# A change to a kernel

A Trainium2 kernel in raw Bass. Each change is traced through the code before it is run; then its result is given, and at the end why.

## The inputs

From the reference program:

~~~python
D_MODEL = 1024
BATCH = 1
SEQ = 256
DEPTH = 1
MIX_WIDTH = 256
CONV_K = 3
GMLP_GROUPS = 4
GMLP_CHUNK = 128
HEAD_DIM = 64
SB_HEADS = MIX_WIDTH // HEAD_DIM
FOX_HEADS = MIX_WIDTH // HEAD_DIM
Q_BLOCK = 128
N_BRANCH = 4
FFN_HIDDEN = -(-8 * D_MODEL // (3 * 256)) * 256
EPS = 1e-6
IN_SPLIT_SIZES = (MIX_WIDTH, MIX_WIDTH, MIX_WIDTH, 2 * MIX_WIDTH, MIX_WIDTH, MIX_WIDTH, MIX_WIDTH,
                  MIX_WIDTH, MIX_WIDTH, MIX_WIDTH, FOX_HEADS, N_BRANCH * D_MODEL)
N_IN = sum(IN_SPLIT_SIZES)
GRID_W = 64
CTX_LEN = 256
N_HEADS = 8
HEAD_DIM_2 = D_MODEL // 16
QK_W = N_HEADS * 2 * HEAD_DIM_2
V_W = N_HEADS * 2 * HEAD_DIM_2
ATTN_SCALE = HEAD_DIM_2 ** -0.5
ROT_FREQS = HEAD_DIM_2 // 4
ROPE_BASE = 10000.0
LAMBDA_STD = 0.1
F_GROUPS = 4
F_GROUP_DIM = D_MODEL // 8
F_W = F_GROUPS * F_GROUP_DIM
Q_OFF = 0
K_OFF = Q_OFF + QK_W
V_OFF = K_OFF + QK_W
F_OFF = V_OFF + V_W
GA_OFF = F_OFF + F_W
GF_OFF = GA_OFF + D_MODEL
PROJ_W = GF_OFF + D_MODEL
N_GROUPS = 4
def setup_inputs(seed=0):
    out = dict(first_inputs(seed))
    for name, value in second_inputs(seed + 1).items():
        if name != "x":
            out[name + "_2"] = value
    return out
def setup_inputs(seed=0):
    import zlib
    import numpy as np
    out = dict(_drawn_inputs(seed))
    spreads = {}
    factors = {'gmlp_ln_g': 5.027,
     'gmlp_ln_b': 8.0,
     'fox_q_norm_g': 7.164,
     'fox_k_norm_g': 6.886,
     'b_mod_2': 3.91,
     'norm1_g_2': 8.0,
     'norm2_g_2': 7.775,
     'lam_q1_2': 64.0,
     'lam_k1_2': 64.0,
     'lam_q2_2': 6.037,
     'lam_k2_2': 5.57,
     'subln_g_2': 8.0,
     'b_router_group_2': 8.0,
     'b_router_expert_2': 8.0,
     'final_g_2': 8.15}
    for name, (base, spread) in spreads.items():
        noise = np.random.default_rng([zlib.crc32(name.encode()), seed]).standard_normal(out[name].shape)
        drawn = base * np.exp(spread * noise) if base else spread * noise
        out[name] = __import__('jax').numpy.asarray(drawn.astype(out[name].dtype))
    for name, factor in factors.items():
        out[name] = (out[name] * factor).astype(out[name].dtype)
    return out
~~~

## The kernel

This version passes the check below. Parts that the changes do not touch are left out, as marked.

~~~python
from contextlib import ExitStack
import numpy as np
import concourse.bass as bass
from concourse import mybir
F32 = mybir.dt.float32
F32R = mybir.dt.float32r
ALU = mybir.AluOpType
ACT = mybir.ActivationFunctionType
AX = mybir.AxisListType
P = 128
D = 1024
SEQ = 256
KT = D // P
TT = SEQ // P
MIX = 256
FFN = 2816
FT_TILES = FFN // P
FFN_GROUPS = -(-FFN // 512)
HEADS1 = 4
HD = 64
# ... lines 21 to 30 left out
COL = 512
# ... lines 32 to 39 left out
Q_OFF, K_OFF, V_OFF, F_OFF, GA_OFF, GF_OFF = 0, 1024, 2048, 3072, 3584, 4608
def shape_tables():
# ... lines 42 to 51 left out
    turn = np.zeros((P, P))
# ... lines 53 to 77 left out
    at, start = {}, 0
    for name, a in parts.items():
        at[name] = (start, a.shape[1])
# ... lines 81 to 89 left out
def plan_chunks(a):
    def cols(w, start, n=COL):
        return w[:, start:start + n].rearrange("(k p) n -> p k n", p=P)
    w_in, w_ffn, w_in2, w_mod = a["w_in"][0], a["w_ffn_in"][0], a["w_in_2"][0], a["w_mod_2"][0]
    out = [("in", cols(w_in, s, min(COL, GATE_RAW - s))) for s in W_IN_STARTS]
# ... lines 95 to 115 stand in the diff
    out.append(("mod_g1", cols(w_mod, 2 * D)))
    out += [("ao", cols(a["w_attn_out_2"][0], COL * h)) for h in range(2)]
    out.append(("mod_g1", cols(w_mod, 2 * D + COL)))
    out += [("out2", cols(a["w_out_2"][0], COL * h)) for h in range(2)]
    out += [("mod_g2", cols(w_mod, 5 * D + COL * h)) for h in range(2)]
    return out
def plan_late(a):
    gate, up, down = (a[f"w_exp_{n}_2"][0] for n in ("gate", "up", "down"))
# ... lines 124 to 137 left out
    for c, (name, src) in enumerate(chunks):
# ... lines 139 to 162 left out
def block_pair_kernel(nc, a, out):
    chunks = plan_chunks(a)
    pieces, units, units_of = plan_units(chunks)
    index = {}
# ... lines 167 to 171 left out
    ctx = ExitStack()
    with ctx:
        def sb(name, shape, dt=F32):
            return ctx.enter_context(nc.sbuf_tensor(name, shape, dt))
        sems = {}
        def sem(name):
            if name not in sems:
                sems[name] = ctx.enter_context(nc.semaphore(name))
            return sems[name]
# ... lines 181 to 197 left out
        modT = sb("modT", [P, 4, KT, 2])
        silu_c = sb("silu_c", [P, KT, 2])
# ... lines 200 to 203 left out
        PM = ctx.enter_context(nc.psum_tensor("mix_ps", [P, 4, 512], F32))
        def at(start, *dims):
            n = int(np.prod(dims))
            v = arena[:, start:start + n]
            if len(dims) == 1:
                return v
            names = "abcd"[:len(dims)]
            return v.rearrange(f"p ({' '.join(names)}) -> p {' '.join(names)}", **dict(zip(names, dims)))
# ... lines 212 to 218 left out
        def feat(name, j=0):
            s, _ = ROWS[name]
            return feat_cols[:, s + j:s + j + 1]
# ... lines 222 to 224 left out
        ident = tab("ident")
# ... lines 226 to 230 left out
        FQK = at(10248, TT, 512)
# ... lines 232 to 238 left out
        lamv = at(18968, 4, HD)
        XN = at(11800, TT, D)
# ... lines 241 to 247 stand in the diff
        KTT = at(2048, KT, 2 * SEQ)
        V2 = at(6144, 4, D)
        SG2 = at(10240, TT, 2 * D)
        O = at(14336, TT, D)
        FN = at(14336, TT, COL)
        DT = at(15360, 2, 512)
        PP = at(16384, 2, 2, 512)
# ... lines 255 to 263 stand in the diff
        Y = at(2048, TT, D)
        XN3 = at(4096, TT, D)
        G2 = at(6144, D)
        JUNK3 = at(0, D)
# ... lines 268 to 283 left out
        place = acts[:, 0:8192].rearrange("p (r h k q) -> p r h k q", r=2, h=2, k=KT)
        four = acts[:, 8192:10240].rearrange("p (h k q) -> p h k q", h=2, k=4)
        def hidden_at(r):
            return acts[:, 4096 * r:4096 * (r + 1)].rearrange("p (b h k q) -> p b h k q", b=2, h=2, k=4)
# ... lines 288 to 306 left out
        def part(w, u):
# ... lines 308 to 325 left out
        def down_made_wait(eng, e):
            eng.wait_ge(late_used, late_at["down", e, 1] + 1)
        def landed_wait(eng, i):
            eng.wait_ge(landed[i % RING], 16 * (i // RING + 1))
        def after(u, n=3):
# ... lines 331 to 333 left out
        def make_hi(act, u):
# ... lines 335 to 338 left out
            nc.scalar.activation(part(w_hi, u), raw_unit(u), ACT.Copy).then_inc(hi_made, 1)
        def make_lo(eng, u):
            unit = units[u]
            eng.wait_ge(hi_made, unit["split"] + 1)
# ... lines 343 to 359 stand in the diff
            eng.wait_ge(made[p % 2], 2 * (p // 2) + 1 + bank)
        def pair_free_wait(eng, p):
            if p >= 2:
                eng.wait_ge(freed[p % 2], 2 * (p // 2))
        def bank(p, b):
            return PG[:, 2 * (p % 2) + b, :]
# ... lines 366 to 368 left out
        DOWN, TURNED = PG[:, 2 * second_pair, :], PG[:, 2 * second_pair + 1, :]
        def gathered_to(g, q):
# ... lines 371 to 380 stand in the diff
            def of_step(p):
                return made[p % 2], 2 * (p // 2) + 2
            name = chunks[i][0]
            c = index[name].index(i)
            if name.startswith("mod"):
                p = mod_step(c) if name == "mod_T" else step["y"] + 2 + 3 * c if name == "mod_g1" else step[name] + c
# ... lines 387 to 393 stand in the diff
        def unit_done(u):
            unit = units[u]
# ... lines 396 to 401 left out
        def whole_chunk(half, k=KT):
# ... lines 403 to 405 left out
        def _(sp):
# ... lines 407 to 416 left out
            for i, q in enumerate(pieces):
# ... lines 418 to 423 left out
                src = chunks[q["chunk"]][1][:, q["k0"]:q["k0"] + q["ks"], :]
# ... lines 425 to 444 left out
                    sp.dma_start(whole_chunk(0), expert_weights["gate", e]).then_inc(sem("rest_in"), 16)
                    sp.dma_start(whole_chunk(1), expert_weights["up", e]).then_inc(sem("rest_in"), 16)
                    sp.wait_ge(sem("rest_up"), i + 1)
                    sp.dma_start(whole_chunk(0, 4), expert_weights["down", e]).then_inc(sem("rest_in"), 16)
# ... lines 449 to 453 left out
        def _(pool):
            def load(dst, src, name, n=16):
                pool.dma_start(dst, src).then_inc(sem(name), n)
# ... lines 457 to 461 left out
            def norm_roots(name):
                for t in range(TT):
                    j = 2 * NORM[name] + t
                    root(rs[:, j:j + 1])
# ... lines 466 to 482 left out
            def lo_up_to(u):
                while at_unit[0] <= u:
                    if units[at_unit[0]]["maker"] == "pool":
                        make_lo(pool, at_unit[0])
                    at_unit[0] += 1
            def end_of(name, c=-1):
# ... lines 489 to 502 stand in the diff
            root(ds[:, 32:48])
            pool.wait_ge(sem("heads_rows"), HEADS2 * TT)
            load(BM[:, 0, :], a["b_mod_2"][:, 2 * D:3 * D].partition_broadcast(P), "late_in")
            load(BM[:, 1, :], a["b_mod_2"][:, 5 * D:6 * D].partition_broadcast(P), "late_in")
# ... lines 507 to 510 left out
            lo_up_to(end_of("out2"))
            norm_roots("x4")
            lo_up_to(len(units) - 1)
            norm_roots("last")
# ... lines 515 to 529 stand in the diff
                pe.wait_ge(cols_dve, 2 * TURN[name] + 1)
                second_half.append(2 * TURN[name] + 2)
            def product(c, outs, first=True, final=True, after_unit=()):
                for n, u in enumerate(units_of[c]):
                    product_unit(u, outs, first, final)
                    if n < len(after_unit):
                        after_unit[n]()
            def product_unit(u, outs, first, final):
                unit = units[u]
                if second_half and unit["k0"] + unit["ks"] > 4 and chunks[unit["chunk"]][0] != "fo":
                    pe.wait_ge(cols_dve, max(second_half))
# ... lines 541 to 562 left out
            def tokens(r, t, k0=0, src=None):
                v = place[:, r] if src is None else src
                return lambda h, k: v[:, h, k0 + k, t * P:(t + 1) * P]
            def rows(p, x_of, n=COL):
                return [(bank(p, t)[:, 0:n], "rows", x_of(t), slice(0, n), True, (made[p % 2], 1)) for t in range(TT)]
            def four_cols(p, r, tiles=4):
                return [(bank(p, m // 2)[:, m % 2 * SEQ:(m % 2 + 1) * SEQ], "cols", lambda h, k: place[:, r, h, k, :],
                         slice(m * P, (m + 1) * P), m % 2 == 0,
                         (made[p % 2], m % 2 * (2 if tiles == 2 else 1))) for m in range(tiles)]
# ... lines 572 to 600 left out
            def stick_scores():
# ... lines 602 to 607 left out
            def fox_turn():
# ... lines 609 to 615 left out
            def stick_sums():
                pe.wait_ge(sem("stick_l"), 1)
                pe.wait_ge(sem("fox_T"), 1)
# ... lines 619 to 629 left out
            def stick_out_and_spatial():
# ... lines 631 to 640 left out
            def fox_scores():
# ... lines 642 to 663 left out
            def fox_probs_turn():
                pe.wait_ge(sem("fox_p"), 1)
                for hd in range(HEADS1):
                    for b in range(3):
                        last = nc.tensor.transpose(PM[:, hd, b * P:(b + 1) * P], T2[:, hd, b * P:(b + 1) * P], ident)
                last.then_inc(sem("fox_p_turned"), 1)
# ... lines 670 to 683 stand in the diff
                    unit = units[u]
# ... lines 685 to 690 stand in the diff
                    for t in range(TT):
                        for k in range(2):
                            xh, xl = (place[:, 1, h, 2 * n + k, t * P:(t + 1) * P] for h in range(2))
                            mm(bank(p, t), xh, hi[:, k, :], start=(k == 0), stop=False)
# ... lines 695 to 705 stand in the diff
                    landed_wait(pe, q)
                return lambda k: raw(held[k // 4])[:, k % 4, :]
# ... lines 708 to 712 left out
            def modulation_rows(c):
                p = mod_step(c)
                pair_free_wait(pe, p)
                strips(p, SILU_B, whole(index["mod_T"][c]), range(KT)).then_inc(made[p % 2], 1)
            def modulation_cols(c):
                p = mod_step(c)
                pe.wait_ge(sem("mod_row"), c + 1)
# ... lines 720 to 753 stand in the diff
                product(index["q"][c], four_cols(step["q"] + c, 1))
            def rope_products(j):
                pe.wait_ge(sem("rope_raw"), j + 1)
                if j >= 2:
                    pe.wait_ge(sem("rope_done"), j - 1)
                mm(PM[:, j % 2, :], tab("turn"), RAW[:, j % 2, :, :], start=True, stop=True).then_inc(sem("rope_rot"), 1)
            def pieces_between(j):
                return [lambda: rope_products(j), lambda: rope_products(j + 1)]
# ... lines 762 to 780 stand in the diff
            pe.wait_ge(sem("rope_done"), 8)
            dft = tab("dft_tok", TT, 512)
# ... lines 783 to 867 left out
            for half in range(2):
                pair_free_wait(pe, step["out2"] + half)
                product(index["out2"][half], rows(step["out2"] + half, lambda t: tokens(1, t)),
                        after_unit=[lambda: mod_spread("mod_g1", 1)] if half == 0 else ())
# ... lines 872 to 1002 left out
        def _(act):
            A = nc.scalar.activation
            chain = [0]
            def link(ins):
                chain[0] += 1
                ins.then_inc(sem("act_chain"), 1)
                act.wait_ge(sem("act_chain"), chain[0])
            at_unit = [0]
            def hi_up_to(u):
                while at_unit[0] <= min(u, len(units) - 1):
                    if units[at_unit[0]]["maker"]:
                        make_hi(act, at_unit[0])
                    at_unit[0] += 1
            def hi_for(name, c=-1):
                hi_up_to(after(units_of[index[name][c]][-1]))
            def take(p, b, out, fn=ACT.Copy, src=None, **kw):
                pair_wait(act, p, b)
                A(out, bank(p, b) if src is None else src, fn, **kw).then_inc(freed[p % 2], 1)
            def norm_squares(name, src, junk):
                j = NORM[name]
                for t in range(TT):
                    A(junk, src[:, t, :], ACT.Square, accum_out=ss[:, 2 * j + t:2 * j + t + 1]).then_inc(squares, 1)
                    act.wait_ge(squares, 2 * j + t + 1)
            def cols(name, r, full, scale=None, shift=None):
                j = TURN[name]
# ... lines 1028 to 1034 stand in the diff
                        kw["scale"] = scale(k)
                    if shift is not None:
# ... lines 1037 to 1042 stand in the diff
                    A(place[:, r, 0, 4:KT, :], full[:, 4:KT, :], ACT.Copy).then_inc(cols_act, 1)
            act.dma_start(x[:, :, :], a["x"][0].rearrange("(t p) d -> p t d", p=P)).then_inc(sem("x_in"), 16)
# ... lines 1045 to 1055 left out
            pair_wait(act, p + 1, 1)
            A(U, bank(p + 1, 1), ACT.Gelu_apprx_tanh).then_inc(freed[(p + 1) % 2], 1)
            hi_for("in", 2)
            pair_wait(act, p + 2, 0)
# ... lines 1060 to 1083 left out
            def stick_softplus():
# ... lines 1085 to 1088 left out
            def fox_T():
                act.wait_ge(sem("fox_turned"), 1)
                link(A(FT[:, 0:2, :], PM[:, 0, :], ACT.Copy))
                A(FT[:, 2:4, :], PM[:, 1, :], ACT.Copy).then_inc(sem("fox_T"), 1)
            def fox_log():
# ... lines 1094 to 1098 left out
            def stick_exp():
                act.wait_ge(sem("stick_logw"), 1)
                A(T1, T1, ACT.Exp).then_inc(sem("stick_w"), 1)
            def fox_exp():
                act.wait_ge(sem("fox_max"), 1)
                for hd in range(HEADS1):
                    for t in range(TT):
                        s = PM[:, hd, 0:P] if t == 0 else PM[:, hd, P:384]
# ... lines 1107 to 1144 stand in the diff
                    pair_wait(act, p, b)
                    A(SILU[:, c % 2, 2 * b:2 * b + 2, :], bank(p, b), ACT.Silu).then_inc(sem("silu_done"), 1)
# ... lines 1147 to 1195 stand in the diff
            for t in range(TT):
                pair_wait(act, p, t)
                A(FN[:, t, :], bank(p, t), ACT.Copy).then_inc(sem("four_rows"), 1)
                act.wait_ge(sem("four_rows"), t + 1)
                act.nop().then_inc(freed[p % 2], 1)
            for g in range(4):
# ... lines 1202 to 1204 left out
                A(DT[:, g % 2, :], PM[:, g % 2, :], ACT.Copy).then_inc(sem("four_A"), 1)
            N = HEADS2 * TT
            def head_rows(m):
                hd, t = m // TT, m % TT
                act.wait_ge(sem("heads_made"), m + 1)
                A(O[:, t, hd * P:(hd + 1) * P], head_slot(m), ACT.Copy).then_inc(sem("heads_rows"), 1)
# ... lines 1211 to 1249 left out
            def gathered(g, q):
                n = 4 * g + q
                act.wait_ge(sem("gathered"), n + 1)
                for i in range(2):
                    k = 2 * q + i
                    A(XF[:, g % 2, k, :], gathered_to(g, q)[:, i * GROUP_SLOTS:(i + 1) * GROUP_SLOTS], ACT.Identity,
                      scale=modT[:, 3, k, 0:1], bias=modT[:, 2, k, 0:1]).then_inc(sem("xf_ready"), 1)
# ... lines 1257 to 1286 left out
        def _(dve):
            V_ = nc.vector
            chain = [0]
            def link(ins):
                chain[0] += 1
                ins.then_inc(sem("vec_chain"), 1)
                dve.wait_ge(sem("vec_chain"), chain[0])
# ... lines 1294 to 1298 left out
            def norm_rows(name, src, dst, g_turn):
                j = NORM[name]
                for t in range(TT):
                    s, r = ss[:, 2 * j + t:2 * j + t + 1], rs[:, 2 * j + t:2 * j + t + 1]
                    dve.wait_ge(squares, 2 * j + t + 1)
                    inv_sqrt(V_.tensor_scalar(r, s, 1.0 / D, EPS, ALU.mult, ALU.add))
                    ins = V_.tensor_scalar(dst[:, t, :], src[:, t, :], r, None, ALU.mult)
                    if g_turn:
                        ins.then_inc(rows_ready, 1)
                    else:
                        link(ins)
            at_unit = [0]
            def lo_up_to(u):
                while at_unit[0] <= min(u, len(units) - 1):
                    if units[at_unit[0]]["maker"] == "dve":
                        make_lo(dve, at_unit[0])
                    at_unit[0] += 1
            def lo_for(name, c=-1):
                lo_up_to(after(units_of[index[name][c]][-1]))
            def split(dst_hi, dst_lo, src, last_sem):
                link(V_.tensor_copy(dst_hi, src))
                V_.tensor_tensor(dst_lo, src, dst_hi, ALU.subtract).then_inc(sem(last_sem), 1)
            def cols(name, r, full, scale=None, shift=None):
                j = TURN[name]
# ... lines 1323 to 1329 stand in the diff
                        ins = V_.tensor_scalar(full[:, k, :], src, scale(k), None, ALU.mult)
                    else:
                        ins = V_.tensor_scalar(full[:, k, :], src, scale(k), shift(k), ALU.mult, ALU.add)
                if r is None:
# ... lines 1334 to 1339 stand in the diff
                V_.tensor_tensor(place[:, r, 1, 4:KT, :], full[:, 4:KT, :], place[:, r, 0, 4:KT, :], ALU.subtract).then_inc(cols_dve, 1)
            def modulation(c):
                p = mod_step(c)
                part, half = c // 2, c % 2
                pair_wait(dve, p, 1)
                b0 = (0, 1, 3, 4)[part] * 8 + 4 * half
                dst = modT[:, part, 4 * half:4 * half + 4, :]
                V_.tensor_tensor(dst, bank(p, 1)[:, 0:8].rearrange("p (m c) -> p m c", c=2),
                                 feats("b_mod_2", b0, 4).unsqueeze(2).to_broadcast([P, 4, 2]), ALU.add).then_inc(freed[p % 2], 2)
                dve.wait_ge(freed[p % 2], 2 * (p // 2 + 1))
                if c in (3, 7):
                    g = "norm1_g_2" if c == 3 else "norm2_g_2"
                    V_.scalar_tensor_tensor(modT[:, part, :, :], modT[:, part, :, :], 1.0,
                                            feats(g, 0, 8).unsqueeze(2).to_broadcast([P, KT, 2]), ALU.add, ALU.mult).then_inc(sem("mod_cols"), 1)
# ... lines 1354 to 1394 left out
            heads = FQK.rearrange("p t (h d) -> p t h d", d=HD)
# ... lines 1396 to 1445 left out
            dve.wait_ge(sem("branch_T"), 3)
            V_.nop().then_inc(sem("stick_o_read"), 1)
# ... lines 1448 to 1459 left out
            V_.tensor_tensor(T2[:, :, P:384], T2[:, :, P:384], fs[:, 36:40].unsqueeze(2).to_broadcast([P, 4, 2 * P]), ALU.mult).then_inc(sem("fox_p"), 1)
            dve.wait_ge(sem("fox_p_turned"), 1)
# ... lines 1462 to 1467 stand in the diff
                    for t in range(TT):
                        pair_wait(dve, p, t)
                        if (half, n, t) == (0, 0, 0):
                            dve.wait_ge(freed[(step["gate"] + 7) % 2], 2 * ((step["gate"] + 7) // 2 + 1))
                            dve.wait_ge(freed[(step["gate"] + 6) % 2], 2 * ((step["gate"] + 6) // 2 + 1))
                        g = sg(2 * n + half, t)
                        m = XN[:, t, half * COL:(half + 1) * COL]
                        if n == 0:
                            V_.tensor_tensor(m, g, bank(p, t), ALU.mult).then_inc(freed[p % 2], 1)
                        else:
                            tmp = TMP[:, t, :]
                            V_.tensor_tensor(tmp, g, bank(p, t), ALU.mult).then_inc(freed[p % 2], 1)
                            dve.wait_ge(freed[p % 2], 2 * (p // 2) + t + 1)
                            ins = V_.tensor_tensor(m, m, tmp, ALU.add)
                            if half == 1 and n == 3:
                                ins.then_inc(rows_ready, 1)
# ... lines 1484 to 1505 stand in the diff
                    V_.tensor_tensor(buf[:, 2 * b:2 * b + 2, :], buf[:, 2 * b:2 * b + 2, :],
                                     bank(p, b).rearrange("p (j q) -> p j q", j=2), ALU.mult).then_inc(freed[p % 2], 1 if tiles == 4 else 2)
                dve.wait_ge(freed[p % 2], 2 * (p // 2 + 1))
                split(dst[:, 0, 0:tiles, :], dst[:, 1, 0:tiles, :], buf[:, 0:tiles, :], done)
            for c in range(FFN_GROUPS):
                lo_for("ffn_u", c)
# ... lines 1512 to 1525 stand in the diff
                V_.tensor_reduce(ds[:, j:j + 1], lamv[:, 2 * j, :], AX.X, ALU.add).then_inc(sem("lam_sums"), 1)
            dve.wait_ge(sem("lam_exp"), 1)
# ... lines 1528 to 1530 left out
            link(V_.tensor_scalar(feat("subln_g_2"), feat("subln_g_2"), 0.8, None, ALU.mult))
            dve.wait_ge(sem("ffn_made"), FFN_GROUPS)
            for t in range(TT):
# ... lines 1534 to 1544 stand in the diff
                raw, rot = RAW[:, j % 2, :, :], ROT[:, j % 2, :, :]
                dve.wait_ge(sem("rope_raw"), j + 1)
# ... lines 1547 to 1550 left out
                V_.tensor_tensor(dst, dst, rot, ALU.add).then_inc(sem("rope_done"), 1)
                dve.wait_ge(sem("rope_done"), j + 1)
            V_.nop().then_inc(sem("kv_ready"), 4)
# ... lines 1554 to 1739 left out
            with dve.If(again == 1):
# ... lines 1741 to 1751 left out
                for i in range(TT * NEXP):
# ... lines 1753 to 1758 left out
                    gate = late_gates[:, t, e:e + 1]
# ... lines 1760 to 1801 left out
~~~

## The check

Each version is built for the chip and then run in the instruction-level simulator with its race detector on. The run must end, and the outputs must be finite and agree with the reference within bounds. A version can fail by a data race, a semaphore race, a deadlock, NaN or inf, wrong values, a read of memory that it has not written, or a refusal by the build. The simulator fills memory that was never written with NaN and refuses most reads of bytes that still belong to an earlier tile.

## Change 1, to the kernel above

~~~diff
--- before.py
+++ after.py
@@ -95,21 +95,25 @@
     out += [("gate", cols(w_in, GATE_RAW + COL * i)) for i in range(8)]
     wb = a["w_branch"][0].rearrange("n c d -> (n c) d")
     out += [("branch", cols(wb, COL * h)) for h in range(2)]
-    out += [("out1", cols(a["w_out"][0], COL * h)) for h in range(2)]
+    mod = [("mod_T", cols(w_mod, D * part + COL * h)) for part in (0, 1, 3, 4) for h in range(2)]
+    out1 = [("out1", cols(a["w_out"][0], COL * h)) for h in range(2)]
+    out += [mod[0], mod[1], out1[0], mod[2], mod[3], out1[1]]
+    out += [("kc", cols(w_in2, K_OFF + COL * i)) for i in range(2)]
     wo = a["w_ffn_out"][0]
     def ffn(kind, i):
         n = min(COL, FFN - COL * i)
         if kind == "ffn_o":
             return kind, wo[COL * i:COL * i + n, :].rearrange("(k p) n -> p k n", p=P)
         return kind, cols(w_ffn, COL * i + (FFN if kind == "ffn_u" else 0), n)
-    mod = [("mod_T", cols(w_mod, D * part + COL * h)) for part in (0, 1, 3, 4) for h in range(2)]
-    out += mod[0:2]
     out.append(ffn("ffn_g", 0))
     for i in range(FFN_GROUPS):
         out.append(ffn("ffn_u", i))
         if i + 1 < FFN_GROUPS:
             out.append(ffn("ffn_g", i + 1))
-        out += [ffn("ffn_o", i), mod[i + 2]]
+        out.append(ffn("ffn_o", i))
+        if i < 4:
+            out.append(mod[i + 4])
+    out += [("vc", cols(w_in2, V_OFF + COL * i)) for i in range(2)]
     for name, start, n in (("q", Q_OFF, 2), ("k", K_OFF, 2), ("v", V_OFF, 2), ("f", F_OFF, 1), ("g2", GA_OFF, 4)):
         out += [(name, cols(w_in2, start + COL * i)) for i in range(n)]
     out.append(("fo", a["w_four_out_2"][0].rearrange("(k p) n -> p k n", p=P)))
@@ -241,7 +245,8 @@
         JUNK = at(14872, D)
         TMP = at(14872, TT, COL)
         TF = at(0, KT, SEQ)
-        SILU = at(2048, 2, 4, SEQ)
+        SILU = at(9472, 2, 4, SEQ)
+        TF_C = at(16384, KT, SEQ)
         def sg(c, t):
             return at(c * 1024 + t * COL if c < 6 else (17944, 16408)[c - 6] + t * COL, COL)
         QT = at(0, KT, SEQ)
@@ -255,9 +260,9 @@
         RAW = at(16384, 2, 2, SEQ)
         ROT = at(17408, 2, 2, SEQ)
         AA = at(18432, 2, 512)
-        CTX = at(14336, TT, D)
-        JUNK_CTX, X3_ROWS = at(11800, D), at(12288, TT, D)
-        XN2, JUNK2 = at(16384, TT, D), at(18432, D)
+        CTX = at(6144, TT, D)
+        JUNK_CTX, X3_ROWS = at(10248, D), at(12288, TT, D)
+        JUNK2 = at(18432, D)
         MODROWS, SILU_B = at(8192, 2, COL), at(9216, KT, 32)
         SILU_E, SPREAD, MODROW = at(0, KT, 32), at(256, P), at(384, COL)
         G1 = at(1024, D)
@@ -343,17 +348,19 @@
             eng.tensor_tensor(part(w_lo, u), raw_unit(u), part(w_hi, u), ALU.subtract).then_inc(lo_made[unit["maker"]], 1)
         step = {}
         n_steps = 0
-        for name, n in (("in", 6), ("gate", 8), ("branch", 8), ("out1", 2), ("ffn", 20),
-                        ("q", 2), ("k", 4), ("v", 4), ("f", 1), ("g2", 4),
+        for name, n in (("in", 6), ("gate", 8), ("branch", 8), ("mod_a", 2), ("out1a", 1), ("mod_b", 2),
+                        ("out1b", 1), ("kc", 2), ("ffn", 16), ("ctx2", 2), ("vc", 2), ("q", 2), ("k", 2), ("v", 2), ("f", 1), ("g2", 4),
                         ("y", 6), ("out2", 2), ("mod_g2", 2)):
             step[name] = n_steps
             n_steps += n
         def mod_step(c):
-            return step["ffn"] + (c if c < 2 else 5 + 3 * (c - 2) if c < 7 else 19)
+            return step["mod_a"] + c if c < 2 else step["mod_b"] + c - 2 if c < 4 else step["ffn"] + 3 * (c - 3)
+        def out1_step(half):
+            return step["out1b"] if half else step["out1a"]
         def gate_step(c):
-            return step["ffn"] + (2 if c == 0 else 1 + 3 * c)
+            return step["ffn"] + (0 if c == 0 else 3 * c - 1)
         def up_step(c):
-            return step["ffn"] + 3 + 3 * c
+            return step["ffn"] + (15 if c == FFN_GROUPS - 1 else 1 + 3 * c)
         made = [sem("pair0_made"), sem("pair1_made")]
         freed = [sem("pair0_freed"), sem("pair1_freed")]
         def pair_wait(eng, p, bank):
@@ -371,10 +378,14 @@
             return PM[:, q, :] if g == 0 else DOWN
         def head_slot(n):
             return PM[:, 3, n % 2 * P:(n % 2 + 1) * P]
-        TURN = {"x1": 0, "merged": 1, "x2": 2, "ctx": 3, "x3": 4, "heads": 5, "y2": 6, "x4": 7}
+        TURN = {"x1": 0, "merged": 1, "ctx": 2, "x2": 3, "ctx2": 4, "x3": 5, "heads": 6, "y2": 7, "x4": 8}
+        def turned_to(name, k):
+            if name == "ctx2":
+                return bank(step["ctx2"] + k // 4, k % 4 // 2)[:, k % 2 * SEQ:(k % 2 + 1) * SEQ]
+            return PM[:, k // 2, k % 2 * SEQ:(k % 2 + 1) * SEQ]
         rows_ready, turned = sem("rows_ready"), sem("turned")
         cols_dve, cols_act = sem("cols_by_vector"), sem("cols_by_scalar")
-        NORM = {"x1": 0, "x2": 1, "ctx": 2, "x3": 3, "x4": 4, "last": 5}
+        NORM = {"x1": 0, "ctx": 1, "x2": 2, "x3": 3, "x4": 4, "last": 5}
         squares = sem("squares")
         block = ctx.enter_context(nc.Block())
         def last_product(i):
@@ -387,7 +398,7 @@
                 return made[p % 2], 2 * (p // 2) + 1
             if name == "ffn_o":
                 return sem("ffn_made"), c + 1
-            steps = {"branch": step["branch"] + 4 * c + 3, "k": step["k"] + 2 * c + 1, "v": step["v"] + 2 * c + 1,
+            steps = {"branch": step["branch"] + 4 * c + 3, "out1": out1_step(c),
                      "fo": step["y"] + 1, "ao": step["y"] + 3 + c}
             of = {"ffn_g": gate_step, "ffn_u": up_step}
             return of_step(of[name](c) if name in of else steps[name] if name in steps else step[name] + c)
@@ -489,14 +500,16 @@
                 return units_of[index[name][c]][-1]
             lo_up_to(end_of("in", 2) + 3)
             root(gm[:, 2:4])
-            lo_up_to(end_of("in", 4) + 3)
+            lo_up_to(end_of("in", 5))
             root(fs[:, 40:56])
-            lo_up_to(end_of("out1"))
+            lo_up_to(end_of("gate", 6))
+            pool.wait_ge(sem("branch_T"), 2)
+            load(CTX, a["ctx_2"][0].rearrange("(t p) d -> p t d", p=P), "ctx_in")
+            lo_up_to(end_of("out1", 0))
+            norm_roots("ctx")
+            lo_up_to(end_of("kc", 0))
             norm_roots("x2")
-            pool.wait_ge(squares, 2 * NORM["x2"] + 2)
-            load(CTX, a["ctx_2"][0].rearrange("(t p) d -> p t d", p=P), "ctx_in")
-            norm_roots("ctx")
-            lo_up_to(units_of[index["q"][0]][-1])
+            lo_up_to(end_of("vc", 0))
             norm_roots("x3")
             lo_up_to(end_of("g2"))
             lo_up_to(end_of("fo"))
@@ -515,15 +528,13 @@
         @block.tensor
         def _(pe):
             mm = nc.tensor.matmul
-            def bank_of(j, k):
-                return PM[:, k // 2, (k % 2) * SEQ:(k % 2 + 1) * SEQ]
-            def turn(name, src):
+            def turn(name, src, groups=range(4)):
                 j = TURN[name]
                 pe.wait_ge(rows_ready, TT * (j + 1))
-                for b in range(4):
+                for b in groups:
                     for k in (2 * b, 2 * b + 1):
                         for t in range(TT):
-                            last = nc.tensor.transpose(bank_of(j, k)[:, t * P:(t + 1) * P], src[:, t, k * P:(k + 1) * P], ident)
+                            last = nc.tensor.transpose(turned_to(name, k)[:, t * P:(t + 1) * P], src[:, t, k * P:(k + 1) * P], ident)
                     last.then_inc(turned, 1)
             second_half = []
             def cols_ready(name):
@@ -670,14 +681,13 @@
             def fox_out():
                 pe.wait_ge(sem("fox_pT"), 1)
                 weigh(T3, FV, PM[:, 0, :], "fox_o")
-            between = {0: stick_scores, 1: fox_turn, 2: stick_sums, 3: stick_out_and_spatial,
-                       4: fox_scores, 5: fox_probs_turn, 6: fox_out}
+            between = {0: stick_scores, 1: fox_turn, 3: stick_sums, 4: stick_out_and_spatial,
+                       5: fox_scores, 6: fox_probs_turn, 7: fox_out}
             for c in range(8):
                 pair_free_wait(pe, step["gate"] + c)
                 product(index["gate"][c], rows(step["gate"] + c, lambda t: tokens(0, t)))
                 if c in between:
                     between[c]()
-            pe.wait_ge(sem("branch_T"), 4)
             for half in range(2):
                 c = index["branch"][half]
                 for u in units_of[c]:
@@ -685,6 +695,7 @@
                     n = unit["k0"] // 2
                     p = step["branch"] + 4 * half + n
                     pair_free_wait(pe, p)
+                    pe.wait_ge(sem("branch_T"), n + 1)
                     pe.wait_ge(hi_made, unit["split"] + 1)
                     pe.wait_ge(lo_made[unit["maker"]], unit["lo"] + 1)
                     hi, lo = part(w_hi, u), part(w_lo, u)
@@ -695,11 +706,6 @@
                             mm(bank(p, t), xh, lo[:, k, :], start=False, stop=False)
                             last = mm(bank(p, t), xl, hi[:, k, :], start=False, stop=(k == 1))
                         last.then_inc(made[p % 2], 1)
-            turn("merged", XN)
-            cols_ready("merged")
-            for half in range(2):
-                pair_free_wait(pe, step["out1"] + half)
-                product(index["out1"][half], rows(step["out1"] + half, lambda t: tokens(0, t)))
             def whole(c):
                 held = sorted({units[u]["piece"] for u in units_of[c]})
                 for q in held:
@@ -720,34 +726,52 @@
                 for m in range(4):
                     last = mm(bank(p, 1)[:, 2 * m:2 * m + 2], MODROWS[:, c % 2, m * P:(m + 1) * P], tab("mod_pick"), start=True, stop=True)
                 last.then_inc(made[p % 2], 1)
+            def out1(half):
+                pair_free_wait(pe, out1_step(half))
+                product(index["out1"][half], rows(out1_step(half), lambda t: tokens(0, t)))
             pe.wait_ge(sem("silu_B"), 1)
+            modulation_rows(0)
+            modulation_rows(1)
+            turn("merged", XN)
+            modulation_cols(0)
+            modulation_cols(1)
+            cols_ready("merged")
+            out1(0)
+            modulation_rows(2)
+            turn("ctx", CTX)
+            modulation_rows(3)
+            modulation_cols(2)
+            modulation_cols(3)
+            out1(1)
+            cols_ready("ctx")
             for c in range(2):
-                modulation_rows(c)
-            turn("x2", XN)
-            for c in range(2):
-                modulation_cols(c)
+                pair_free_wait(pe, step["kc"] + c)
+                product(index["kc"][c], four_cols(step["kc"] + c, 1), after_unit=[lambda: None, lambda: turn("x2", XN)] if c == 1 else ())
             cols_ready("x2")
             def up(chunk, p, r, after_unit=()):
                 pair_free_wait(pe, p)
                 product(chunk, four_cols(p, r, tiles=chunks[chunk][1].shape[2] // P), after_unit=after_unit)
             def down(r, e):
                 return lambda t: tokens(None, t, src=hidden_at(r)[:, e % 2])
-            up(index["ffn_g"][0], gate_step(0), 1)
+            up(index["ffn_g"][0], gate_step(0), 0)
             for c in range(FFN_GROUPS):
-                up(index["ffn_u"][c], up_step(c), 1, after_unit=[lambda: modulation_cols(c + 1)] if c >= 1 else ())
+                up(index["ffn_u"][c], up_step(c), 0, after_unit=[lambda: modulation_cols(c + 3)] if 1 <= c <= 4 else ())
                 if c + 1 < FFN_GROUPS:
-                    up(index["ffn_g"][c + 1], gate_step(c + 1), 1)
+                    up(index["ffn_g"][c + 1], gate_step(c + 1), 0)
+                else:
+                    for half in range(2):
+                        pair_free_wait(pe, step["ctx2"] + half)
+                        turn("ctx2", CTX, range(2 * half, 2 * half + 2))
                 pe.wait_ge(sem("ffn_hidden"), c + 1)
-                outs = [(PM[:, 2 * t + half, :], "rows", down(0, c)(t), slice(half * COL, (half + 1) * COL), True,
+                outs = [(PM[:, 2 * t + half, :], "rows", down(1, c)(t), slice(half * COL, (half + 1) * COL), True,
                          (sem("ffn_made"), t * half)) for t in range(TT) for half in range(2)]
                 product(index["ffn_o"][c], outs, first=(c == 0), final=(c == FFN_GROUPS - 1))
-                modulation_rows(c + 2)
-            modulation_cols(7)
-            pe.wait_ge(sem("x_2"), 4)
-            turn("ctx", XN2)
-            cols_ready("ctx")
-            pe.wait_ge(cols_dve, 2 * TURN["ctx"] + 2)
-            turn("x3", X3_ROWS)
+                if c < 4:
+                    modulation_rows(c + 4)
+            cols_ready("ctx2")
+            for c in range(2):
+                pair_free_wait(pe, step["vc"] + c)
+                product(index["vc"][c], rows(step["vc"] + c, lambda t: tokens(0, t)), after_unit=[lambda: None, lambda: turn("x3", X3_ROWS)] if c == 1 else ())
             cols_ready("x3")
             for c in range(2):
                 pair_free_wait(pe, step["q"] + c)
@@ -762,19 +786,11 @@
             for j in range(2):
                 rope_products(j)
             for c in range(2):
-                p = step["k"] + 2 * c
-                pair_free_wait(pe, p)
-                pair_free_wait(pe, p + 1)
-                product(index["k"][c], [(bank(p + m // 2, m % 2), "cols", lambda h, k: place[:, :, h, k, :],
-                                         slice(m * P, (m + 1) * P), True, (made[(p + m // 2) % 2], 1)) for m in range(4)],
-                        after_unit=pieces_between(2 + 2 * c))
+                pair_free_wait(pe, step["k"] + c)
+                product(index["k"][c], four_cols(step["k"] + c, 1), after_unit=pieces_between(2 + 2 * c))
             for c in range(2):
-                p = step["v"] + 2 * c
-                pair_free_wait(pe, p)
-                pair_free_wait(pe, p + 1)
-                product(index["v"][c], [(bank(p + t // 2, t % 2), "rows", tokens(t // 2, t % 2), slice(0, COL), True,
-                                         (made[(p + t // 2) % 2], 1)) for t in range(4)],
-                        after_unit=pieces_between(6) if c == 0 else ())
+                pair_free_wait(pe, step["v"] + c)
+                product(index["v"][c], rows(step["v"] + c, lambda t: tokens(1, t)), after_unit=pieces_between(6) if c == 0 else ())
             pair_free_wait(pe, step["f"])
             product(index["f"][0], rows(step["f"], lambda t: tokens(1, t)))
             pe.wait_ge(sem("four_rows"), 2)
@@ -1028,7 +1044,7 @@
                 for k in range(4, KT):
                     if k % 2 == 0:
                         act.wait_ge(turned, 4 * j + k // 2 + 1)
-                    src = PM[:, k // 2, (k % 2) * SEQ:(k % 2 + 1) * SEQ]
+                    src = turned_to(name, k)
                     kw = {}
                     fn = ACT.Copy
                     if scale is not None:
@@ -1037,6 +1053,8 @@
                         kw["bias"] = shift(k)
                         fn = ACT.Identity
                     link(A(full[:, k, :], src, fn, **kw))
+                if name == "ctx2":
+                    act.nop().then_inc(freed[(step["ctx2"] + 1) % 2], 2)
                 if r is None:
                     act.nop().then_inc(cols_act, 1)
                 else:
@@ -1107,38 +1125,52 @@
                         d = T2[:, hd, 0:P] if t == 0 else T2[:, hd, P:384]
                         last = A(d, s, ACT.Exp, bias=fs[:, 24 + 4 * t + hd:25 + 4 * t + hd], accum_out=fs[:, 32 + 4 * t + hd:33 + 4 * t + hd])
                         last.then_inc(sem("fox_e"), 1)
-            between = {0: (stick_softplus, fox_log), 1: (fox_T,), 2: (stick_exp,), 4: (fox_exp,)}
+            between = {1: (stick_softplus, fox_log, fox_T), 3: (stick_exp,), 5: (fox_exp,)}
             for c in range(8):
                 hi_for("gate", c)
                 for t in range(TT):
                     take(step["gate"] + c, t, sg(c, t), ACT.Sigmoid)
                 for f in between.get(c, ()):
                     f()
+            act.wait_ge(sem("ctx_in"), 16)
+            norm_squares("ctx", CTX, JUNK_CTX)
             A(silu_c[:, :, 0], feats("c_2", 0, 8), ACT.Silu)
             A(silu_c[:, :, 1], feats("c_ctx_2", 0, 8), ACT.Silu).then_inc(sem("silu_c"), 1)
             hi_for("branch", 1)
-            cols("merged", 0, TF)
-            hi_for("out1", 1)
-            act.wait_ge(sem("x_1"), 4)
-            norm_squares("x2", x, JUNK)
             def mod_copy(c):
                 p = mod_step(c)
                 pair_wait(act, p, 0)
                 if c >= 2:
                     pair_wait(act, mod_step(c - 2), 1)
                 A(MODROWS[:, c % 2, :], bank(p, 0), ACT.Copy).then_inc(sem("mod_row"), 1)
-            for c in range(2):
-                mod_copy(c)
-            cols("x2", 1, TF, scale=lambda k: feat("norm_ffn_g", k))
+            mod_copy(0)
+            mod_copy(1)
+            cols("merged", 0, TF)
+            hi_for("out1", 0)
+            mod_copy(2)
+            mod_copy(3)
+            act.wait_ge(sem("mod_cols"), 1)
+            cols("ctx", 1, TF_C, scale=lambda k: modT[:, 1, k, 1:2], shift=lambda k: modT[:, 0, k, 1:2])
+            hi_for("out1", 1)
+            act.wait_ge(sem("x_1"), 4)
+            norm_squares("x2", x, JUNK)
+            hi_for("kc", 0)
+            def take_kc(c):
+                p = step["kc"] + c
+                for b in range(2):
+                    k = 4 * c + 2 * b
+                    take(p, b, KTT[:, k:k + 2, 0:SEQ], src=bank(p, b).rearrange("p (j q) -> p j q", j=2))
+            take_kc(0)
+            hi_up_to(units_of[index["kc"][1]][-1])
+            cols("x2", 0, TF, scale=lambda k: feat("norm_ffn_g", k))
+            hi_for("kc", 1)
+            take_kc(1)
             for c in range(6):
                 p = gate_step(c)
                 if c >= 2:
                     hi_for("ffn_o", c - 2)
-                    mod_copy(c)
+                    mod_copy(c + 2)
                 hi_for("ffn_g", c)
-                if c == 2:
-                    act.wait_ge(sem("ctx_in"), 16)
-                    norm_squares("ctx", CTX, JUNK_CTX)
                 if c >= 2:
                     act.wait_ge(sem("ffn_hidden"), c - 1)
                 for b in range(2 if c < FFN_GROUPS - 1 else 1):
@@ -1147,49 +1179,36 @@
                     act.wait_ge(sem("silu_done"), 2 * c + b + 1)
                     act.nop().then_inc(freed[p % 2], 1 if c < FFN_GROUPS - 1 else 2)
             hi_for("ffn_o", 4)
-            mod_copy(6)
             hi_for("ffn_o")
-            mod_copy(7)
+            cols("ctx2", 0, TF_C, scale=lambda k: modT[:, 1, k, 1:2], shift=lambda k: modT[:, 0, k, 1:2])
             act.wait_ge(sem("lam_sums"), 2)
             A(ds[:, 2:4], ds[:, 0:2], ACT.Exp).then_inc(sem("lam_exp"), 1)
-            hi_up_to(units_of[index["q"][0]][-1])
             act.wait_ge(sem("x_2"), 4)
             norm_squares("x3", x, JUNK2)
-            act.wait_ge(sem("mod_cols"), 2)
-            cols("ctx", 0, TF, scale=lambda k: modT[:, 1, k, 1:2], shift=lambda k: modT[:, 0, k, 1:2])
+            def take_v(name, c, t0):
+                p = step[name] + c
+                for t in range(TT):
+                    take(p, t, V2[:, t0 + t, c * COL:(c + 1) * COL])
+            hi_for("vc", 0)
+            take_v("vc", 0, 0)
+            hi_up_to(units_of[index["vc"][1]][-1])
             cols("x3", 1, TF, scale=lambda k: modT[:, 1, k, 0:1], shift=lambda k: modT[:, 0, k, 0:1])
-            for j in range(4):
-                p = step["q"] + j // 2
-                hi_for("q", j // 2)
+            hi_for("vc", 1)
+            take_v("vc", 1, 0)
+            for j in range(8):
+                name, c = ("q", "k")[j // 4], j % 4 // 2
+                p = step[name] + c
+                hi_for(name, c)
                 if j >= 2:
                     act.wait_ge(sem("rope_done"), j - 1)
                 pair_wait(act, p, j % 2)
                 A(RAW[:, j % 2, :, :], bank(p, j % 2), ACT.Copy).then_inc(sem("rope_raw"), 1)
                 act.wait_ge(sem("rope_raw"), j + 1)
                 act.nop().then_inc(freed[p % 2], 1)
-            for j in range(4):
-                p = step["k"] + j
-                hi_for("k", j // 2)
-                act.wait_ge(sem("rope_done"), 3 + j)
-                for b in range(2):
-                    pair_wait(act, p, b)
-                    link(A(KTT[:, 2 * j + b, 0:SEQ], bank(p, b)[:, 0:SEQ], ACT.Copy))
-                    ins = A(RAW[:, j % 2, b, :], bank(p, b)[:, SEQ:512], ACT.Copy)
-                    if b == 0:
-                        link(ins)
-                    else:
-                        ins.then_inc(sem("rope_raw"), 1)
-                        act.wait_ge(sem("rope_raw"), 5 + j)
-                    act.nop().then_inc(freed[p % 2], 1)
-            for j in range(4):
-                p = step["v"] + j
-                hi_for("v", j // 2)
-                for b in range(2):
-                    pair_wait(act, p, b)
-                    c = j // 2
-                    A(V2[:, 2 * (j % 2) + b, c * COL:(c + 1) * COL], bank(p, b), ACT.Copy).then_inc(sem("v_copied"), 1)
-                    act.wait_ge(sem("v_copied"), 2 * j + b + 1)
-                    act.nop().then_inc(freed[p % 2], 1)
+            for c in range(2):
+                hi_for("v", c)
+                take_v("v", c, 2)
+            act.wait_ge(freed[(step["v"] + 1) % 2], 2 * ((step["v"] + 1) // 2 + 1))
             act.nop().then_inc(sem("kv_ready"), 4)
             p = step["f"]
             hi_for("f")
@@ -1323,7 +1342,7 @@
                 for k in range(4):
                     if k % 2 == 0:
                         dve.wait_ge(turned, 4 * j + k // 2 + 1)
-                    src = PM[:, k // 2, (k % 2) * SEQ:(k % 2 + 1) * SEQ]
+                    src = turned_to(name, k)
                     if scale is None:
                         ins = V_.tensor_copy(full[:, k, :], src)
                     elif shift is None:
@@ -1334,6 +1353,8 @@
                     ins.then_inc(cols_dve, 2)
                     return
                 link(ins)
+                if name == "ctx2":
+                    V_.nop().then_inc(freed[step["ctx2"] % 2], 2)
                 link(V_.tensor_copy(place[:, r, 0, 0:4, :], full[:, 0:4, :]))
                 V_.tensor_tensor(place[:, r, 1, 0:4, :], full[:, 0:4, :], place[:, r, 0, 0:4, :], ALU.subtract).then_inc(cols_dve, 1)
                 dve.wait_ge(cols_act, j + 1)
@@ -1462,6 +1483,9 @@
             V_.tensor_copy(T3, PM[:, :, 0:384]).then_inc(sem("fox_pT"), 1)
             dve.wait_ge(sem("fox_o"), 1)
             split(place[:, 1, 0, 6:8, :], place[:, 1, 1, 6:8, :], o, "branch_T")
+            link(V_.memset(SILU_B, 0.0))
+            dve.wait_ge(sem("silu_c"), 1)
+            V_.tensor_copy(SILU_B[:, :, 0:2], silu_c[:, :, :]).then_inc(sem("silu_B"), 1)
             for half in range(2):
                 for n in range(4):
                     p = step["branch"] + 4 * half + n
@@ -1484,22 +1508,26 @@
                             else:
                                 link(ins)
             cols("merged", 0, TF)
-            link(V_.memset(SILU_B, 0.0))
-            dve.wait_ge(sem("silu_c"), 1)
-            V_.tensor_copy(SILU_B[:, :, 0:2], silu_c[:, :, :]).then_inc(sem("silu_B"), 1)
-            for half in range(2):
-                p = step["out1"] + half
+            modulation(0)
+            modulation(1)
+            norm_rows("ctx", CTX, CTX, True)
+            def add_out1(half):
+                p = out1_step(half)
                 for t in range(TT):
                     pair_wait(dve, p, t)
                     xs = x[:, t, half * COL:(half + 1) * COL]
                     V_.tensor_tensor(xs, xs, bank(p, t), ALU.add).then_inc(sem("x_1"), 1)
                     dve.wait_ge(sem("x_1"), 2 * half + t + 1)
                     V_.nop().then_inc(freed[p % 2], 1)
-            lo_for("out1")
+            add_out1(0)
+            modulation(2)
+            modulation(3)
+            dve.wait_ge(sem("mod_cols"), 1)
+            cols("ctx", 1, TF_C, scale=lambda k: modT[:, 1, k, 1:2], shift=lambda k: modT[:, 0, k, 1:2])
+            add_out1(1)
             norm_rows("x2", x, XN, True)
-            for c in range(2):
-                modulation(c)
-            cols("x2", 1, TF, scale=lambda k: feat("norm_ffn_g", k))
+            V_.nop().then_inc(rows_ready, TT)
+            cols("x2", 0, TF, scale=lambda k: feat("norm_ffn_g", k))
             def hidden(p, buf, dst, tiles, done):
                 for b in range(tiles // 2):
                     pair_wait(dve, p, b)
@@ -1512,14 +1540,12 @@
                 dve.wait_ge(sem("silu_done"), 2 * c + (2 if c < FFN_GROUPS - 1 else 1))
                 if c >= 2:
                     dve.wait_ge(sem("ffn_made"), c - 1)
-                if c >= 1:
-                    modulation(c + 1)
-                hidden(up_step(c), SILU[:, c % 2], hidden_at(0)[:, c % 2],
+                if 1 <= c <= 4:
+                    modulation(c + 3)
+                hidden(up_step(c), SILU[:, c % 2], hidden_at(1)[:, c % 2],
                        4 if c < FFN_GROUPS - 1 else 2, "ffn_hidden")
-                if c == 3:
-                    dve.wait_ge(sem("ctx_in"), 16)
-                    norm_rows("ctx", CTX, XN2, True)
             lo_for("ffn_o")
+            cols("ctx2", 0, TF_C, scale=lambda k: modT[:, 1, k, 1:2], shift=lambda k: modT[:, 0, k, 1:2])
             dve.wait_ge(sem("small2"), 16 * 6)
             for j in range(2):
                 link(V_.tensor_tensor(lamv[:, 2 * j, :], lamv[:, 2 * j, :], lamv[:, 2 * j + 1, :], ALU.mult))
@@ -1534,11 +1560,8 @@
                 for half in range(2):
                     xs = x[:, t, half * COL:(half + 1) * COL]
                     V_.tensor_tensor(xs, xs, PM[:, 2 * t + half, :], ALU.add).then_inc(sem("x_2"), 1)
-            modulation(7)
             dve.wait_ge(sem("x_2"), 4)
             norm_rows("x3", x, X3_ROWS, True)
-            dve.wait_ge(sem("mod_cols"), 2)
-            cols("ctx", 0, TF, scale=lambda k: modT[:, 1, k, 1:2], shift=lambda k: modT[:, 0, k, 1:2])
             cols("x3", 1, TF, scale=lambda k: modT[:, 1, k, 0:1], shift=lambda k: modT[:, 0, k, 0:1])
             for j in range(8):
                 dst = QT[:, 2 * j:2 * j + 2, :] if j < 4 else KTT[:, 2 * (j - 4):2 * (j - 4) + 2, SEQ:2 * SEQ]
~~~

### Trace

1. Hunks in order.
- Chunk plan: mod_T 0..3 interleave with out1. New kc (2) precedes ffn, mod_T 4..7 follow `ffn_o` 0..3, and vc (2) follows ffn.
- Arena: SILU to 9472, new TF_C 16384, CTX to 6144, JUNK_CTX to 10248, XN2 gone.
- Step table: new names and new `mod_step`, `out1_step`, `gate_step`, `up_step`.
- TURN and NORM renumbered. `turned_to` sends ctx2 into pair banks. `last_product` changed.
- Pool: order of lo parts, roots and CTX load.
- PE: `turn(groups)`, attention pieces shifted, `branch_T` wait per n, `out1`, kc, ffn on r=0/hidden 1, ctx2, vc, k and v halved.
- ACT: between-table, ctx squares, mod copies, `take_kc`, ctx2 nop on freed, `take_v`, rope loop of 8.
- DVE: SILU_B early, modulation order, `add_out1`, nop on rows_ready, ctx2 nop on freed.

2. Step numbers: in 0-5, gate 6-13, branch 14-21, mod_a 22-23, out1a 24, mod_b 25-26, out1b 27, kc 28-29, ffn 30-45, ctx2 46-47, vc 48-49, q 50-51, k 52-53, v 54-55, f 56. Is ffn covered once? gate_step gives 30, 32, 35, 38, 41, 44. up_step gives 31, 34, 37, 40, 43, 45. mod_step 4..7 gives 33, 36, 39, 42. All sixteen numbers appear once.

3. Does PE reach the pairs in order around out1? The order is rows 22, rows 23, cols 22, cols 23, out1a 24, rows 25, rows 26, cols 25, cols 26, out1b 27. Rows 26 needs `freed[0] >= 26`, which is step 24 freed. DVE runs `add_out1(0)` before `modulation(2)`, so no cycle arises. Rows 25 needs step 23 freed, and `modulation(1)` comes earlier. It closes.

4. Loads against use: mod0, mod1, out1_0, mod2, mod3, out1_1, kc, then g0, u0, g1, o0, mod4, and so on to vc. PE consumes in the same order, so the ring does not invert.

5. Arena. CTX covers 6144..8191, MODROWS 8192..9215, SILU_B 9216..9471, SILU 9472..11519, XN 11800..13847. All are disjoint. JUNK_CTX 10248..11271 overlaps SILU, but ACT writes the first before the second in program order, with waits between. TF_C 16384..18431 overlaps gates 6 and 7 (16408.., 17944..), whose last DVE reads precede the merged rows that PE turns before ctx. KTT 2048..6143 overlaps gates 2-5; `take_kc` runs after `x_1 >= 4`, beyond those reads. V2 rows 0-1 overwrite CTX only after `pair_wait` on vc, later on PE than the ctx2 transposes. What held 6144.. and 9216.. during the mixer is in left-out lines.

6. place. ctx goes to r=1 once the branch products are behind `turned`. x2 goes to r=0 after out1. hidden_at(1) is written after an up product, so after the kc reads. These orders hold.

7. The attention shift. PE runs stick_sums after gate 3, and ACT waits in `stick_exp` after gate 3. fox_turn on PE and fox_T on ACT both follow gate 1. fox_exp and fox_scores both follow gate 5. They agree as printed; the lo makers are left out.

8. rows_ready: x1 gives 2, merged 4, ctx 6, x2 8, and the nop makes 10 for ctx2. `turn("x2")` waits for 8. The line `V_.nop().then_inc(rows_ready, TT)` follows directly on the t=1 `tensor_scalar` of `norm_rows`, with no wait between. The Trainium skill's PSUM page says a nop is a sequencer instruction whose increment can fire while earlier engine work is in flight. From 6, t=0 gives 7 and the nop gives 9, so the wait for 8 may pass before t=1's XN rows are complete. Every other printed nop in this code has a wait or `link` in front. This is a possible semaphore race, dependent on timing.

9. turned. ctx2 has j=4, so it waits for 17..20. Two calls with groups 0-1 and 2-3 raise it by 4 in all. That count agrees.

10. What does ctx2 do to its pairs' counters? freed: DVE adds 2 to `freed[0]` and ACT adds 2 to `freed[1]`, so steps 46 and 47 are accounted for. made: the PE code is `pair_free_wait(pe, step["ctx2"] + half)` and then `turn("ctx2", CTX, ...)`. The whole body of `turn` is printed, and its only increment is `last.then_inc(turned, 1)`. Neither cols function increments made.

11. Do the waits allow for that? `pair_wait` is `eng.wait_ge(made[p % 2], 2 * (p // 2) + 1 + bank)`, so it assumes every earlier step of the pair gave 2. Even steps 0..44 are 23 steps, so `made[0]` = 46. The two-tile steps still give 2, through `m % 2 * (2 if tiles == 2 else 1)`. Step 46 adds 0. vc 0 is step 48: `rows` gives 1 per t, so `made[0]` = 48. ACT in `take_v("vc", 0, 0)` waits for 2*24+1+0 = 49.

12. Could a later product supply the 49th? The next even step is q 0, step 50. PE first does `pair_free_wait(pe, 50)`, `freed[0] >= 50`. freed[0] after ctx2 is 2*24 = 48, and steps 48's two increments come only from ACT's `take`, which is the blocked instruction. PE therefore stops at q 0 at the latest. ACT also never reaches `cols("x3", ...)`, so DVE's cols wait on `cols_act` does not advance. The cycle is ACT on made[0], PE on ACT, DVE on ACT.

13. Odd pair, for completeness: steps 1..45 give 46, step 47 adds 0, vc 1 gives 48, while its waits are 49 and 50. It has the same shortfall. `last_product` for vc 0 would ask for 50 as well.

14. k and v: four_cols and rows give 2 per step, and `take_v` frees 2. The rope loop frees 1 per j, two per step, and `rope_done` is waited one pair behind. These are consistent but not reached.

15. Weighing: the nop on rows_ready is met earlier but depends on overtaking one short vector instruction. The missing made increments for steps 46 and 47 bind on every schedule and leave ACT at 48 of 49. The forecast is that the run stops in a deadlock at the first vc evacuation; the rows_ready race is the second candidate.

Verdict before the run: it deadlocks (chance of passing: 4 in 100).

### Result

The version failed with a semaphore race.

~~~text
SemaphoreRace: PE (I-2777) waits for semaphore $125 rows_ready >= 8, which can be met by DVE (I-9804) (incremented it to 8) and also by DVE (I-9805) (incremented it to 10): on hardware the wait may pass after either.
~~~

## Trying a fix

Step 8 found it: DVE's t=1 row write lifts rows_ready to 8, and the unheld nop adds TT to reach 10. The nop needs a wait for 8 first. Steps 10 to 12 found a second fault: steps 46 and 47 owe made two each, so PE must add them.

~~~diff
--- before.py
+++ after.py
@@ -762,4 +762,5 @@
                     for half in range(2):
                         pair_free_wait(pe, step["ctx2"] + half)
+                        pe.nop().then_inc(made[(step["ctx2"] + half) % 2], 2)
                         turn("ctx2", CTX, range(2 * half, 2 * half + 2))
                 pe.wait_ge(sem("ffn_hidden"), c + 1)
@@ -1527,4 +1528,5 @@
             add_out1(1)
             norm_rows("x2", x, XN, True)
+            dve.wait_ge(rows_ready, TT * (TURN["x2"] + 1))
             V_.nop().then_inc(rows_ready, TT)
             cols("x2", 0, TF, scale=lambda k: feat("norm_ffn_g", k))
~~~

The nop now follows both increments that PE's wait for 8 counts. Each made addition follows pair_free_wait, hence the products and waits of steps 44 and 45; nothing waits for 47 or 48, and vc then reaches 49 and 50. The PE nop takes its form from the other engines. The main risk is a later fault that the race stopped from showing: arena reuse around 6144 and 9216, or the lo makers in left-out lines. Chance of passing: 62 in 100.

The patched version passed the check.

The pass confirms that both repairs together close the reported race and leave no deadlock; the patched version was not run on a chip, and neither hunk was tested alone. It cures the order: the nop now waits for 8, and the ctx2 steps supply their `made` counts. DVE gives up only a possible overlap of that nop with the second row tile. The risk placed in left-out lines was a guess.

## Why change 1 failed

The deciding rule is that an increment which a wait does not count, and which could meet it in place of one that it counts, has to be ordered after that wait, or after the increments that it counts. The nop had neither order. Before the change no printed nop raised `rows_ready`: the increments for ctx came from `norm_rows("ctx", CTX, XN2, True)`, after `cols("x2", ...)` had waited for the turn.

By the nop rule of the Trainium skill's PSUM page, a chip could read stale rows of `XN`; that is a real hazard, though no run shows it.

The second fault has its own rule: a step that takes a pair has to raise `made` by 2 as well as `freed`, since `pair_wait` computes its count from the step number. No run showed that deadlock alone; it rests on the recount.

The trace in hindsight. Step 15 went wrong. Step 8 had the exact lines and values, yet step 15 said the race "depends on overtaking one short vector instruction" and put the deadlock first because it holds on every schedule. It assumed that the checker needs the bad timing to occur. The detector objects to the missing order itself. The PE code also places `turn("x2", XN)` inside kc, well before the ctx2 steps, so the race is met first.

Steps 10 to 13 recount correctly.

To carry over. When an increment is added that a wait on another engine does not count, check that it is ordered after the increments which that wait counts, or after the wait itself; either is enough. A nop that merely follows an engine instruction in program order has not waited for it to complete. Where neither order holds and the increment could meet the wait in place of a counted one, the fault counts as certain under this race detector, and is ranked by where it is met.
